# A change to a kernel

A Trainium2 kernel in Tile for eight cores. Each change is traced through the code before it is run; then its result is given, and at the end why.

## The inputs

From the reference program:

~~~python
D_MODEL = 1024
BATCH = 1
SEQ = 1024
DEPTH = 1
MIX_WIDTH = D_MODEL
SGU_WIDTH = MIX_WIDTH // 2
SGU_GROUPS = 8
SGU_GROUP_DIM = SGU_WIDTH // SGU_GROUPS
CHUNK = 128
DIFF_WIDTH = MIX_WIDTH - SGU_WIDTH
DIFF_HEADS = 4
DIFF_HEAD_DIM = DIFF_WIDTH // (2 * DIFF_HEADS)
DIFF_V_DIM = 2 * DIFF_HEAD_DIM
Q_BLOCK = 128
REL_BUCKETS = 32
REL_MAX_DIST = 128
PEER_HEADS = 8
PEER_N_KEYS = 128
PEER_EXPERTS = PEER_N_KEYS * PEER_N_KEYS
PEER_TOPK = 16
PEER_KEY_DIM = 256
PEER_HALF = PEER_KEY_DIM // 2
PEER_TOKEN_BLOCK = 128
IN_COLS = 2 * SGU_WIDTH + 3 * DIFF_WIDTH
N_ADA = 6
EPS = 1e-6
kernel_name = "hybrid_sgu_diffattn_peer_block"
_drawn_inputs = setup_float32
def setup_float32(seed: int = 0) -> dict:
    key = jax.random.key(0)
    ks = jax.random.split(key, 20)
    f32 = jnp.float32
    D = D_MODEL
    nrm = lambda k, shape, s: jax.random.normal(k, shape, f32) * s
    return {
        "x": nrm(ks[0], (BATCH, SEQ, D), 1.0),
        "c": nrm(ks[1], (BATCH, D), 1.0),
        "w_ada": nrm(ks[2], (DEPTH, D, N_ADA * D), 0.5 * D ** -0.5),
        "b_ada": nrm(ks[3], (DEPTH, N_ADA * D), 0.01),
        "norm_g": 1.0 + nrm(ks[4], (DEPTH, 4, D), 0.05),
        "w_in": nrm(ks[5], (DEPTH, D, IN_COLS), D ** -0.5),
        "sgu_ln_g": 1.0 + nrm(ks[6], (DEPTH, SGU_WIDTH), 0.05),
        "sgu_ln_b": nrm(ks[7], (DEPTH, SGU_WIDTH), 0.01),
        "sgu_w": nrm(ks[8], (DEPTH, SGU_GROUPS, CHUNK, CHUNK), CHUNK ** -0.5),
        "sgu_b": 1.0 + nrm(ks[9], (DEPTH, SGU_GROUPS, CHUNK), 0.1),
        "diff_lambda": nrm(ks[10], (DEPTH, 4, DIFF_HEAD_DIM), 0.1),
        "diff_subln_g": 1.0 + nrm(ks[11], (DEPTH, DIFF_V_DIM), 0.05),
        "rel_bias": nrm(ks[12], (REL_BUCKETS, DIFF_HEADS), 0.5),
        "w_out": nrm(ks[13], (DEPTH, MIX_WIDTH, D), MIX_WIDTH ** -0.5),
        "peer_w_query": nrm(ks[14], (DEPTH, D, PEER_HEADS * PEER_KEY_DIM), D ** -0.5),
        "peer_sub_keys": nrm(ks[15], (DEPTH, PEER_HEADS, 2, PEER_N_KEYS, PEER_HALF), PEER_HALF ** -0.5),
        "peer_u": nrm(ks[16], (DEPTH, PEER_EXPERTS, D), D ** -0.5),
        "peer_v": nrm(ks[17], (DEPTH, PEER_EXPERTS, D), D ** -0.5),
    }
def setup_float32(seed=0):
    import zlib
    import numpy as np
    out = dict(_drawn_inputs(seed))
    spreads = {}
    factors = {'sgu_ln_b': 5.417}
    for name, (base, spread) in spreads.items():
        noise = np.random.default_rng([zlib.crc32(name.encode()), seed]).standard_normal(out[name].shape)
        drawn = base * np.exp(spread * noise) if base else spread * noise
        out[name] = __import__('jax').numpy.asarray(drawn.astype(out[name].dtype))
    for name, factor in factors.items():
        out[name] = (out[name] * factor).astype(out[name].dtype)
    return out
def setup_inputs():
    return {k: jnp.asarray(v).astype(jnp.bfloat16) for k, v in setup_float32(0).items()}
~~~

## The kernel

This version passes the check below.

~~~python
import math
import numpy as np
import concourse.bass as bass
from concourse import mybir
F32 = mybir.dt.float32
F16 = mybir.dt.float16
BF16 = mybir.dt.bfloat16
U16 = mybir.dt.uint16
ALU = mybir.AluOpType
ACT = mybir.ActivationFunctionType
AX = mybir.AxisListType
ALL = ("core_a", "core_b", "hbm")
GROUPS = [list(range(8))]
EPS = 1e-6
MASKED = -60000.0
def input_shard_spec():
    return {
        "x": (None, ALL, None),
        "peer_u": (None, ALL, None),
        "peer_v": (None, ALL, None),
    }
def _bucket_onehot():
    n = np.maximum(np.arange(-1023, 1024), 0)
    nf = np.maximum(n, 1).astype(np.float32)
    large = 16 + (np.log(nf / np.float32(16)) / np.float32(math.log(8.0)) * np.float32(16)).astype(np.int32)
    b = np.where(n < 16, n, np.minimum(large, 31))
    e = np.zeros((33, 2048), np.float16)
    for i in range(2047):
        d = 1023 - i
        if d >= 0:
            e[b[d + 1023], i] = 1.0
        else:
            e[32, i] = 1.0
    return e
def kernel(tc, ins, outs):
    with tc.manual_schedule():
        _body(tc, ins, outs)
def _body(tc, ins, outs):
    nc = tc.nc
    V, S, P, PE, SY = nc.vector, nc.scalar, nc.gpsimd, nc.tensor, nc.sync
    pid = SY.partition_id()
    x_d = ins["x"][0]
    wada_d = ins["w_ada"][0]
    win_d = ins["w_in"][0]
    wout_d = ins["w_out"][0]
    wq_d = ins["peer_w_query"][0]
    sk_d = ins["peer_sub_keys"][0]
    u_d = ins["peer_u"][0]
    v_d = ins["peer_v"][0]
    out_d = outs[0][0]
    eye = np.eye(128, dtype=np.float16)
    c_eye = nc.inline_tensor(eye, name="c_eye")
    c_anti = nc.inline_tensor(np.ascontiguousarray(eye[::-1]), name="c_anti")
    c_bkt = nc.inline_tensor(_bucket_onehot(), name="c_bkt")
    c_tri = nc.inline_tensor(np.triu(np.ones((128, 128), np.float16)), name="c_tri")
    c_ind = nc.inline_tensor(np.kron(np.eye(8), np.ones((1, 64))).astype(np.float16), name="c_ind")
    lr_d = nc.dram_tensor("lr_scratch", [4, 1152], F16)
    gr_d = nc.dram_tensor("gr_scratch", [16, 128], F16)
    pool = tc.alloc_tile_pool(name="main", bufs=1)
    placed = []
    reserved = {}
    def T(shape, dt, name, a=0, b=99):
        size = 2 if dt in (F16, BF16, U16) else 4
        for n in shape[1:]:
            size *= n
        off = place(name, (size + 63) // 64 * 64, a, b)
        return pool.tile(shape, dt, name=name, tag=name, offset=off)
    def place(name, size, a, b):
        if name in reserved:
            return reserved[name]
        off = 0
        for o, e in sorted((o, o + z) for o, z, f, l in placed if f <= b and a <= l):
            if off + size <= o:
                break
            off = max(off, e)
        assert off + size <= 207 * 1024, (name, off, size)
        placed.append((off, size, a, b))
        return off
    K = 1024
    for n, z, f, l in (
        ("UT", 32 * K, 1, 9), ("wq", 32 * K, 3, 6), ("vsb", 32 * K, 7, 11), ("act", 32 * K, 6, 11), ("win", 24 * K, 0, 2), ("wing", 16 * K, 1, 3),
        ("grecv0", 8 * K, 8, 11), ("grecv1", 8 * K, 8, 11), ("grecv2", 8 * K, 8, 11), ("grecv3", 8 * K, 8, 11),
        ("h2all0", 8 * K, 5, 9), ("h2all1", 8 * K, 5, 9), ("gsend0", 8 * K, 8, 8), ("gsend1", 8 * K, 8, 8),
        ("oa0", 4 * K, 8, 8), ("oa1", 4 * K, 8, 8), ("ob0", 4 * K, 8, 8), ("ob1", 4 * K, 8, 8),
        ("grow", 4 * K, 0, 99), ("x1", 4 * K, 0, 99), ("junk", 2 * K, 0, 99), ("iot", 4 * K, 5, 8),
        ("wout", 16 * K, 0, 4), ("kall", 8 * K, 1, 3), ("vall", 8 * K, 1, 3),
    ):
        reserved[n] = place(n, z, f, l)
    ps = tc.alloc_tile_pool(name="ps", bufs=4, space=bass.MemoryType.PSUM)
    ps2 = tc.alloc_tile_pool(name="ps2", bufs=2, space=bass.MemoryType.PSUM)
    def bank(dt=F32, shape=(128, 512)):
        return ps.tile(list(shape), dt, name="bank", tag="bank")
    def bank2():
        return ps2.tile([128, 1024], F32, name="bank2", tag="bank2")
    warm = T([128, 8], F32, "warm", 0, 0)
    P.memset(warm[:], 0.0)
    smA = T([64, 128], BF16, "smA", 0, 0)
    P.memset(smA[:], 0.0)
    smB = T([64, 128], BF16, "smB", 0, 0)
    P.memset(smB[:], 0.0)
    rbx = T([33, 4], BF16, "rbx", 0, 2)
    P.memset(rbx[:], MASKED)
    mhalf = T([128, 8], F32, "mhalf")
    P.memset(mhalf[:], -0.5)
    ident = T([128, 128], F16, "ident")
    S.dma_start(out=ident[:], in_=c_eye[:])
    bada_v = ins["b_ada"][0].rearrange("(a b) -> a b", b=128)
    wada_v = wada_d.rearrange("(k p) n -> p k n", p=128)
    win_v = win_d.rearrange("(k p) n -> p k n", p=128)
    S.dma_start(out=smA[0:8, :], in_=ins["c"][0].rearrange("(a b) -> a b", b=128))
    wadaA = T([128, 8, 256], BF16, "wadaA", 0, 0)
    SY.dma_start(out=wadaA[:], in_=wada_v[:, :, bass.ds(pid * 256, 256)])
    SY.dma_start(out=smA[8:10, :], in_=bada_v[bass.ds(pid * 2, 2), :])
    xb = T([128, 1024], BF16, "xb", 0, 4)
    S.dma_start(out=xb[:], in_=x_d)
    S.dma_start(out=rbx[0:32, :], in_=ins["rel_bias"][:, :])
    ewin = T([33, 1152], F16, "ewin", 0, 2)
    SY.dma_start(out=ewin[:], in_=c_bkt[:, bass.ds((7 - pid) * 128, 1152)])
    P.dma_start(out=smB[8:40, :], in_=ins["norm_g"][0].rearrange("n (a b) -> (n a) b", b=128))
    P.dma_start(out=smB[46:47, :], in_=ins["diff_subln_g"][0:1, :])
    SY.dma_start(out=smB[42:46, :], in_=bada_v[bass.ds(pid * 4 + 16, 4), :])
    win = T([128, 8, 1536], BF16, "win", 0, 2)
    SY.dma_start(out=win[:, :, 512:1024], in_=win_v[:, :, 1536:2048])
    lamb = T([128, 256], BF16, "lamb", 0, 2)
    P.dma_start(out=lamb[:], in_=ins["diff_lambda"].rearrange("o a b -> o (a b)").broadcast_to([128, 256]))
    anti = T([128, 128], F16, "anti", 0, 3)
    P.dma_start(out=anti[:], in_=c_anti[:])
    sgub = T([8, 128], BF16, "sgub", 0, 3)
    P.dma_start(out=sgub[:], in_=ins["sgu_b"][0])
    ind8 = T([8, 512], F16, "ind8", 0, 3)
    P.dma_start(out=ind8[:], in_=c_ind[:])
    S.activation(warm[:], warm[:], ACT.Tanh)
    identb = T([128, 128], BF16, "identb")
    V.tensor_copy(identb[:], ident[:])
    junk = T([128, 1024], BF16, "junk")
    st = T([128, 16], F32, "st")
    def rstd_of(out, ms, w=1):
        P.tensor_scalar(out, ms, EPS, None, ALU.add)
        P.tensor_tensor(out, out, mhalf[:, 0:w], ALU.pow)
    tp = bank(BF16, (128, 1024))
    PE.transpose(tp[:, 0:64], smA[:], identb[0:64, 0:64])
    smt = T([128, 64], F32, "smt")
    cT = T([128, 16], F32, "cT", 0, 0)
    V.tensor_copy(cT[:], tp[:, 0:16])
    th = T([128, 8], F32, "th", 0, 0)
    S.activation(th[:], tp[:, 0:8], ACT.Tanh, scale=0.5)
    V.tensor_scalar(cT[:, 0:8], cT[:, 0:8], 0.5, None, ALU.mult)
    scT = T([128, 8], F16, "scT", 0, 4)
    V.scalar_tensor_tensor(scT[:], th[:], 1.0, cT[:, 0:8], ALU.add, ALU.mult)
    S.activation(junk[:], xb[:], ACT.Square, scale=1.0 / 32, accum_out=st[:, 0:1])
    def modulation(wa, n, name, bias, mark=None):
        mps = bank()
        for j in range(n):
            for k in range(8):
                PE.matmul(mps[:, j:j + 1], wa[:, k, j * 128:(j + 1) * 128], scT[:, k:k + 1], start=(k == 0), stop=(k == 7))
        mine = T([128, n], F32, name + "_mine", 0, 4)
        V.tensor_tensor(mine[:], mps[:, 0:n], bias, ALU.add)
        if mark is not None:
            V.tensor_copy(mark, mine[0:1, 0:2])
        every = T([128, 8, n], F32, name)
        with tc.collective(replica_groups=GROUPS, shared_outs=[every[:]], sems=1) as cc:
            inc = cc.remote_dma_broadcast_einops(every[:], mine[:], remote_sem=cc.sems[0], repeat="R p f -> S p R f")
            cc.wait_inc(cc.sems[0], inc, acquire=[every[:]])
        return every[:].rearrange("p r f -> p (r f)")
    def warmup(n):
        wb = bank()
        for _ in range(n):
            PE.matmul(wb[:], identb[:], xb[:, 0:512], start=True, stop=True)
    modA = modulation(wadaA, 2, "modA", cT[:, 8:10], win[0:1, 0, 1024:1026])
    SY.dma_start(out=win[:, :, 1024:1536], in_=win_v[:, :, 2048:2560])
    rbh = T([33, 4], F16, "rbh", 2, 2)
    V.tensor_copy(rbh[:], rbx[:])
    lrs = T([4, 1152], F16, "lrs", 2, 2)
    lb = [bank(), bank(), bank()]
    for j in range(3):
        PE.matmul(lb[j][0:4, 0:384], rbh[:], ewin[:, j * 384:j * 384 + 384], start=True, stop=True)
    V.tensor_copy(lrs[:, 0:384], lb[0][0:4, 0:384])
    S.copy(lrs[:, 384:768], lb[1][0:4, 0:384])
    V.tensor_copy(lrs[:, 768:1152], lb[2][0:4, 0:384])
    S.dma_start(out=lr_d[:, :], in_=lrs[:])
    S.dma_start(out=win[:, :, 0:512], in_=win_v[:, :, 1024:1536])
    tpb = bank(BF16, (128, 1024))
    PE.transpose(tpb[:, 0:64], smB[:], identb[0:64, 0:64])
    V.tensor_copy(smt[:], tpb[:, 0:64])
    ngT = smt[:, 8:40]
    rstd_of(st[:, 1:2], st[:, 0:1])
    dgx = T([128, 128], F16, "dgx", 0, 5)
    V.tensor_scalar(dgx[:], ident[:], st[:, 1:2], None, ALU.mult)
    tpx = [bank(), bank()]
    for k in range(8):
        PE.matmul(tpx[k // 4][:, k % 4 * 128:k % 4 * 128 + 128], xb[:, k * 128:(k + 1) * 128], dgx[:], start=True, stop=True)
    hk = T([128, 4, 1024], F16, "hk", 2, 3)
    SY.dma_start(out=hk[:], in_=bass.AP(lr_d, 0, [[1, 128], [1152, 4], [1, 1024]]))
    warmup(4)
    def scale_T(src, dst, a, b):
        for i in range(4):
            sl = slice(i * 128, i * 128 + 128)
            V.tensor_scalar(dst[0][:, i, :], src[0][:, sl], a[:, i:i + 1], b[:, i:i + 1], ALU.mult, ALU.add)
            S.activation(dst[1][:, i, :], src[1][:, sl], ACT.Identity, bias=b[:, 4 + i:5 + i], scale=a[:, 4 + i:5 + i])
    a1c = T([128, 8], F32, "a1c", 0, 1)
    V.scalar_tensor_tensor(a1c[:], modA[:, 8:16], 1.0, ngT[:, 0:8], ALU.add, ALU.mult)
    hT = [T([128, 4, 128], F16, f"hT{i}", 1, 3) for i in range(2)]
    scale_T(tpx, hT, a1c, modA[:, 0:8])
    qT = T([128, 2, 4, 128], F16, "qT", 1, 3)
    P.memset(qT[:], 0.0)
    kT = T([128, 512], F16, "kT", 1, 3)
    kb = bank()
    for h in range(4):
        for k in range(8):
            PE.matmul(kb[:, h * 128:(h + 1) * 128], win[:, k, 512 + h * 128:640 + h * 128], hT[k // 4][:, k % 4, :], start=(k == 0), stop=(k == 7))
    S.copy(kT[:], kb[:])
    vv = T([128, 512], F16, "vv", 1, 3)
    vb = bank()
    for k in range(8):
        PE.matmul(vb[:], hT[k // 4][:, k % 4, :], win[:, k, 1024:1536], start=(k == 0), stop=(k == 7))
    V.tensor_copy(vv[:], vb[:])
    lsum = T([128, 4], F32, "lsum", 2, 2)
    ljunk = T([128, 128], F32, "ljunk", 2, 2)
    for i in range(2):
        V.tensor_tensor(ljunk[:, 0:64], lamb[:, i * 128:i * 128 + 64], lamb[:, i * 128 + 64:i * 128 + 128], ALU.mult)
        V.tensor_reduce(lsum[:, i:i + 1], ljunk[:, 0:64], AX.X, ALU.add)
    S.activation(lsum[:, 2:4], lsum[:, 0:2], ACT.Exp)
    nlam = T([128, 1], F32, "nlam")
    V.scalar_tensor_tensor(nlam[:], lsum[:, 3:4], -0.2, lsum[:, 2:3], ALU.add, ALU.subtract)
    subg = T([128, 1], F32, "subg", 0, 4)
    V.tensor_scalar(subg[:], smt[:, 46:47], 0.8, None, ALU.mult)
    kall = T([128, 8, 512], F16, "kall", 1, 3)
    vall = T([128, 8, 512], F16, "vall", 1, 3)
    with tc.collective(replica_groups=GROUPS, shared_outs=[kall[:], vall[:]], sems=2) as cc:
        inc = cc.remote_dma_broadcast_einops(kall[:], kT[:], remote_sem=cc.sems[0], repeat="R p f -> S p R f")
        inc2 = cc.remote_dma_broadcast_einops(vall[:], vv[:], remote_sem=cc.sems[1], repeat="R p f -> S p R f")
        cc.wait_inc(cc.sems[0], inc, acquire=[kall[:]])
        cc.wait_inc(cc.sems[1], inc2, acquire=[vall[:]])
    qb = bank()
    for h in range(4):
        for k in range(8):
            PE.matmul(qb[:, h * 128:(h + 1) * 128], win[:, k, h * 128:128 + h * 128], hT[k // 4][:, k % 4, :], start=(k == 0), stop=(k == 7))
    for c in range(2):
        hp = slice(c * 64, c * 64 + 64)
        V.tensor_scalar(qT[hp, c], qb[hp, :].rearrange("p (h t) -> p h t", h=4), 0.125, None, ALU.mult)
    warmup(12)
    sguw = T([128, 8, 128], BF16, "sguw", 1, 3)
    tri = T([128, 128], F16, "tri", 1, 3)
    lnb = T([128, 2, 512], BF16, "lnb", 1, 3)
    wadaB = T([128, 8, 512], BF16, "wadaB", 1, 4)
    wout = T([128, 8, 1024], BF16, "wout", 0, 4)
    sk = T([128, 16, 128], BF16, "sk", 1, 6)
    uns = [T([128, 1024], BF16, f"un{i}", 3 if i < 4 else 5, 7) for i in range(8)]
    wq = T([128, 8, 2048], BF16, "wq", 3, 6)
    wq_v = wq_d.rearrange("(k p) n -> p k n", p=128)
    UT = T([128, 8, 2048], BF16, "UT", 1, 9)
    def load_u(et):
        SY.dma_start(out=uns[et % 8][:], in_=u_d[et * 128:(et + 1) * 128, :])
    def load_wq(n):
        SY.dma_start(out=wq[:, :, n * 512:(n + 1) * 512], in_=wq_v[:, :, n * 512:(n + 1) * 512])
    wing = T([128, 8, 1024], BF16, "wing", 1, 3)
    P.tensor_copy(wadaB[0:1, 0, 0:8], kall[0:1, 0, 0:8])
    SY.dma_start(out=wadaB[:], in_=wada_v[:, :, bass.ds(pid * 512 + 2048, 512)])
    SY.dma_start(out=wing[:], in_=win_v[:, :, 0:1024])
    SY.dma_start(out=sguw[:], in_=ins["sgu_w"][0].rearrange("g t s -> t g s"))
    SY.dma_start(out=tri[:], in_=c_tri[:])
    SY.dma_start(out=lnb[:, 0, :], in_=ins["sgu_ln_g"][0:1, :].broadcast_to([128, 512]))
    SY.dma_start(out=lnb[:, 1, :], in_=ins["sgu_ln_b"][0:1, :].broadcast_to([128, 512]))
    def later_loads():
        SY.dma_start(out=wout[:], in_=wout_d.rearrange("(k p) n -> p k n", p=128))
        SY.dma_start(out=sk[:], in_=sk_d.rearrange("h c n k -> (h c n) k").rearrange("(p j) k -> p j k", p=128))
        load_wq(0)
        for et in range(4):
            load_u(et)
        for n in range(1, 4):
            load_wq(n)
    def transpose_u(et, eng):
        tpu = bank(BF16, (128, 1024))
        un = uns[et % 8]
        for k in range(8):
            PE.transpose(tpu[:, k * 128:(k + 1) * 128], un[:, k * 128:(k + 1) * 128], identb[:])
        (V.tensor_copy if eng == "v" else S.copy)(UT[:, :, et * 128:(et + 1) * 128], tpu[:].rearrange("p (k e) -> p k e", k=8))
        if et < 8:
            load_u(et + 8)
    vg = T([128, 512], F32, "vg", 2, 3)
    ug = T([128, 512], F16, "ug", 2, 3)
    bs = T([128, 8], F32, "bs", 2, 3)
    vn = T([128, 512], F32, "vn", 2, 3)
    vln = T([128, 512], F16, "vln", 2, 3)
    wsT = T([128, 8, 128], F16, "wsT", 2, 3)
    ab = T([128, 1024], F16, "ab", 2, 4)
    abT = T([128, 8, 128], F16, "abT", 3, 4)
    zb = {}
    def sgu_in(i):
        if i == 0:
            zb[0] = bank2()
        c0 = (512, 0)[i]
        for k in range(8):
            PE.matmul(zb[0][:, i * 512:i * 512 + 512], hT[k // 4][:, k % 4, :], wing[:, k, c0:c0 + 512], start=(k == 0), stop=(k == 7))
        S.activation((vg, ug)[i][:], zb[0][:, i * 512:i * 512 + 512], ACT.Gelu_apprx_tanh)
    def sgu_norm():
        V.bn_stats(bs[:, 0:6], vg[:])
        V.bn_aggr(st[:, 2:4], bs[:, 0:6])
        rstd_of(st[:, 4:5], st[:, 3:4])
        V.scalar_tensor_tensor(vn[:], vg[:], st[:, 2:3], lnb[:, 0, :], ALU.subtract, ALU.mult)
    def sgu_norm2():
        V.scalar_tensor_tensor(vln[:], vn[:], st[:, 4:5], lnb[:, 1, :], ALU.mult, ALU.add)
    def sgu_w():
        tps = bank(BF16, (128, 1024))
        for g in range(8):
            PE.transpose(tps[:, g * 128:(g + 1) * 128], sguw[:, g, :], identb[:])
        V.tensor_tensor(wsT[:], tps[:].rearrange("p (g t) -> p g t", g=8), tri[:].unsqueeze(1).broadcast_to([128, 8, 128]), ALU.mult)
    def sgu_mix():
        mx = bank()
        PE.matmul(mx[:], sgub[:], ind8[:], start=True, stop=False)
        for g in range(8):
            PE.matmul(mx[:, g * 64:(g + 1) * 64], wsT[:, g, :], vln[:, g * 64:(g + 1) * 64], start=False, stop=(g == 7))
        V.tensor_tensor(ab[:, 0:512], mx[:], ug[:], ALU.mult)
    def sgu_T():
        tpg = bank(F16, (128, 1024))
        for k in range(4):
            PE.transpose(tpg[:, k * 128:(k + 1) * 128], ab[:, k * 128:(k + 1) * 128], ident[:])
        S.copy(abT[:, 0:4, :], tpg[:, 0:512].rearrange("p (k t) -> p k t", k=4))
    pp = [T([128, 1024], F16, f"pp{i}", 3, 3) for i in range(6)]
    dd = [T([128, 128], F16, f"dd{i}", 3, 3) for i in range(6)]
    aa = [T([128, 512], F16, f"aa{i}", 3, 3) for i in range(4)]
    nms = [T([128, 4], F32, f"nm{i}", 3, 3) for i in range(8)]
    so = T([128, 8], F32, "so", 3, 3)
    lbs = {}
    def logits(u):
        h, c = u // 2, u % 2
        lb2 = lbs[u] = bank2()
        for hf in range(2):
            sl = slice(hf * 512, hf * 512 + 512)
            PE.matmul(lb2[:, sl], anti[:], hk[:, h, sl], start=True, stop=False)
            PE.matmul(
                lb2[:, sl], qT[:, c, h, :], kall[:, hf * 4:hf * 4 + 4, h * 128:(h + 1) * 128],
                start=False, stop=True,
            )
        V.tensor_reduce(nms[u][:, 0:1], lb2[:], AX.X, ALU.max, negate=True)
        S.activation(pp[u % 6][:], lb2[:], ACT.Exp, bias=nms[u][:, 0:1], accum_out=nms[u][:, 1:2])
    def diag(u):
        nm, d = nms[u], dd[u % 6]
        V.reciprocal(nm[:, 2:3], nm[:, 1:2])
        if u % 2 == 0:
            V.tensor_scalar(d[:], ident[:], nm[:, 2:3], None, ALU.mult)
        else:
            V.tensor_scalar(d[:], ident[:], nm[:, 2:3], nlam[:, 0:1], ALU.mult, ALU.mult)
    obs_ = {}
    def combine(h, hf):
        at = bank()
        for b in range(4):
            j = hf * 4 + b
            for c in range(2):
                u = 2 * h + c
                PE.matmul(at[:, b * 128:(b + 1) * 128], pp[u % 6][:, j * 128:(j + 1) * 128], dd[u % 6][:], start=(c == 0), stop=(c == 1))
        ats = aa[(2 * h + hf) % 4]
        S.copy(ats[:], at[:])
    def pv(h):
        if h == 0:
            obs_[0] = bank()
        ob = obs_[0]
        for j in range(8):
            src = aa[(2 * h + j // 4) % 4]
            PE.matmul(
                ob[:, h * 128:(h + 1) * 128], src[:, (j % 4) * 128:(j % 4 + 1) * 128],
                vall[:, j, h * 128:(h + 1) * 128], start=(j == 0), stop=(j == 7),
            )
        S.activation(junk[:, h * 128:(h + 1) * 128], ob[:, h * 128:(h + 1) * 128], ACT.Square, scale=128.0 ** -0.5, accum_out=so[:, h:h + 1])
        rstd_of(so[:, 4 + h:5 + h], so[:, h:h + 1])
    def norm_head(h):
        V.tensor_scalar(ab[:, 512 + h * 128:640 + h * 128], obs_[0][:, h * 128:(h + 1) * 128], so[:, 4 + h:5 + h], None, ALU.mult)
    tpa = {}
    def head_T(h):
        if h == 0:
            tpa[0] = bank(F16, (128, 1024))
        k = 4 + h
        PE.transpose(tpa[0][:, k * 128:(k + 1) * 128], ab[:, k * 128:(k + 1) * 128], ident[:])
        S.activation(abT[:, k, :], tpa[0][:, k * 128:(k + 1) * 128], ACT.Copy, scale=subg[:, 0:1])
    skT = T([128, 16, 128], BF16, "skT", 1, 6)
    def keys_T(q):
        tpk = bank(BF16, (128, 1024))
        for k in range(8):
            PE.transpose(tpk[:, k * 128:(k + 1) * 128], sk[:, q * 8 + k, :], identb[:])
        V.tensor_copy(
            skT[:].rearrange("k c (m j) -> k j (c m)", j=16)[:, q * 8:q * 8 + 8],
            tpk[:].rearrange("p (j n) -> p j n", j=8))
    ones16 = T([128, 128], F16, "ones16", 3, 6)
    P.memset(ones16[:], 1.0)
    grow = T([128, 2, 1024], F16, "grow")
    gd = [T([128, 8, 128], F16, "gd0", 3, 4), T([128, 8, 128], F16, "gd1", 5, 6)]
    def gate_rows(i):
        for hf in range(2):
            gp = bank()
            PE.matmul(gp[:], ones16[:], gd[i][:, hf * 4:hf * 4 + 4, :], start=True, stop=True)
            S.copy(grow[:, i, hf * 512:hf * 512 + 512], gp[:])
    def combine_pair(h):
        combine(h, 0)
        combine(h, 1)
    def ymm(yb, ks, first, last):
        for k in ks:
            for n in range(2):
                PE.matmul(yb[n][:, 0:512], abT[:, k, :], wout[:, k, n * 512:(n + 1) * 512], start=(k == first), stop=(k == last))
    logits(0)
    logits(1)
    logits(2)
    modB = modulation(wadaB, 4, "modB", smt[:, 42:46], wout[0:1, 0, 0:2])
    later_loads()
    diag(0)
    logits(3)
    diag(1)
    logits(4)
    combine_pair(0)
    diag(2)
    logits(5)
    diag(3)
    pv(0)
    sgu_w()
    logits(6)
    combine_pair(1)
    diag(4)
    norm_head(0)
    logits(7)
    diag(5)
    pv(1)
    combine_pair(2)
    diag(6)
    diag(7)
    norm_head(1)
    sgu_in(0)
    sgu_norm()
    combine_pair(3)
    pv(2)
    sgu_in(1)
    head_T(0)
    head_T(1)
    pv(3)
    transpose_u(0, "v")
    a2c = T([128, 8], F32, "a2c", 3, 6)
    V.scalar_tensor_tensor(a2c[:], modB[:, 16:24], 1.0, ngT[:, 16:24], ALU.add, ALU.mult)
    gcol = T([128, 16], F16, "gcol", 3, 6)
    V.tensor_tensor(gcol[:, 0:8], modB[:, 0:8], ngT[:, 8:16], ALU.mult)
    V.tensor_tensor(gcol[:, 8:16], modB[:, 24:32], ngT[:, 24:32], ALU.mult)
    P.tensor_tensor(gd[0][:], ident[:].unsqueeze(1).broadcast_to([128, 8, 128]), gcol[:, 0:8].unsqueeze(2).broadcast_to([128, 8, 128]), ALU.mult)
    sgu_norm2()
    norm_head(2)
    sgu_mix()
    head_T(2)
    norm_head(3)
    sgu_T()
    gate_rows(0)
    head_T(3)
    yb = [bank2(), bank2()]
    ymm(yb, (4, 5, 6, 0, 1, 2, 3, 7), 4, 7)
    keys_T(0)
    yg = T([128, 1024], F32, "yg", 4, 4)
    x1 = T([128, 1024], F32, "x1")
    x1h = T([128, 1024], F16, "x1h", 4, 5)
    halves = [slice(0, 512), slice(512, 1024)]
    for n in range(2):
        S.activation(junk[:, halves[n]], yb[n][:, 0:512], ACT.Square, scale=1.0 / 32, accum_out=st[:, 5 + n:6 + n])
    for n in (1, 0):
        V.tensor_tensor(yg[:, halves[n]], yb[n][:, 0:512], grow[:, 0, halves[n]], ALU.mult)
    P.tensor_tensor(st[:, 6:7], st[:, 5:6], st[:, 6:7], ALU.add)
    rstd_of(st[:, 6:7], st[:, 6:7])
    transpose_u(1, "s")
    for n in range(2):
        sl = slice(n * 512, n * 512 + 512)
        V.scalar_tensor_tensor(x1[:, sl], yg[:, sl], st[:, 6:7], xb[:, sl], ALU.mult, ALU.add)
        S.activation(junk[:, sl], x1[:, sl], ACT.Square, scale=1.0 / 32, accum_out=st[:, 7 + n:8 + n])
    P.tensor_tensor(st[:, 7:8], st[:, 7:8], st[:, 8:9], ALU.add)
    rstd_of(st[:, 9:10], st[:, 7:8])
    V.tensor_copy(x1h[:], x1[:])
    keys_T(1)
    warmup(12)
    V.tensor_scalar(dgx[:], ident[:], st[:, 9:10], None, ALU.mult)
    tp2 = [bank(), bank()]
    for k in range(8):
        PE.matmul(tp2[k // 4][:, k % 4 * 128:k % 4 * 128 + 128], x1h[:, k * 128:(k + 1) * 128], dgx[:], start=True, stop=True)
    h2T = [T([128, 4, 128], F16, f"h2T{i}", 5, 6) for i in range(2)]
    scale_T(tp2, h2T, a2c, modB[:, 8:16])
    h2all = [T([128, 8, 512], F16, f"h2all{i}", 5, 9) for i in range(2)]
    with tc.collective(replica_groups=GROUPS, shared_outs=[t[:] for t in h2all], sems=2) as cc:
        incs = [
            cc.remote_dma_broadcast_einops(h2all[i][:], h2T[i][:].rearrange("p k t -> p (k t)"), remote_sem=cc.sems[i], repeat="R p f -> S p R f")
            for i in range(2)
        ]
        for i in range(2):
            cc.wait_inc(cc.sems[i], incs[i], acquire=[h2all[i][:]])
    TC = 16
    iot = T([128, 128, TC], F16, "iot", 5, 8)
    P.iota(iot[:], [[1, 128], [0, TC]], base=0, channel_multiplier=0, allow_small_or_imprecise_dtypes=True)
    iot16 = T([128, 16, 128], F16, "iot16", 5, 7)
    P.iota(iot16[:], [[1, 16], [0, 128]], base=0, channel_multiplier=0, allow_small_or_imprecise_dtypes=True)
    P.tensor_copy(uns[4][0:1, 0:8], h2T[0][0:1, 0, 0:8])
    for et in range(4, 8):
        load_u(et)
    qqT = T([128, 16, 128], F16, "qqT", 6, 6)
    sc = T([128, 16, 128], F32, "sc", 6, 7)
    qps = {}
    def query(q):
        qp = qps[q] = bank2()
        for i in range(4):
            hc = q * 4 + i
            for k in range(8):
                PE.matmul(qp[:, i * 128:(i + 1) * 128], wq[:, k, hc * 128:(hc + 1) * 128], h2T[k // 4][:, k % 4, :], start=(k == 0), stop=(k == 7))
        S.copy(qqT[:, q * 4:q * 4 + 4, :], qp[:, 0:512].rearrange("p (i t) -> p i t", i=4))
    def score(q):
        qp = qps[q]
        for i in range(4):
            hc = q * 4 + i
            PE.matmul(qp[:, 512 + i * 128:640 + i * 128], qqT[:, hc, :], skT[:, hc, :], start=True, stop=True)
        S.copy(sc[:, q * 4:q * 4 + 4, :], qp[:, 512:1024].rearrange("p (i t) -> p i t", i=4))
    P.tensor_tensor(gd[1][:], ident[:].unsqueeze(1).broadcast_to([128, 8, 128]), gcol[:, 8:16].unsqueeze(2).broadcast_to([128, 8, 128]), ALU.mult)
    query(0)
    transpose_u(2, "s")
    for q in range(4):
        if q < 3:
            query(q + 1)
        score(q)
    gate_rows(1)
    for et in range(3, 4):
        transpose_u(et, "s")
    act = T([128, 16, 4, 8, 32], BF16, "act", 6, 11)
    def unit(n):
        hh, et = n // 16, n % 16
        ub_ = bank()
        for k in range(8):
            PE.matmul(
                ub_[:], UT[:, k, et * 128:(et + 1) * 128],
                h2all[k // 4][:, :, k % 4 * 128 + hh * 64:k % 4 * 128 + hh * 64 + 64],
                start=(k == 0), stop=(k == 7),
            )
        S.activation(
            act[:, et, hh * 2:hh * 2 + 2].rearrange("p c r t -> p r c t"),
            ub_[:].rearrange("p (r c t) -> p r c t", r=8, c=2), ACT.Gelu_apprx_tanh,
        )
    def experts(lo, hi):
        for n in range(lo, hi):
            if 4 <= n + 1 < 16:
                transpose_u(n + 1, "s")
            unit(n)
    vsb = T([128, 16, 1024], BF16, "vsb", 7, 11)
    experts(0, 8)
    SY.dma_start(out=vsb[:], in_=v_d.rearrange("(t p) d -> p t d", p=128))
    experts(8, 11)
    NEG = -3.0e38
    s16 = T([128, 16, 16], F32, "s16", 6, 7)
    i16 = T([128, 16, 16], U16, "i16", 6, 7)
    srs = [T([128, 128], F32, f"sr{i}", 6, 7) for i in range(4)]
    def top16(vals, idxs, srcs, work):
        n = range(len(srcs))
        for i in n:
            V.max(vals[i][:, 0:8], srcs[i])
        for i in n:
            V.max_index(idxs[i][:, 0:8], vals[i][:, 0:8], srcs[i])
        for i in n:
            V.match_replace(work[i], vals[i][:, 0:8], srcs[i], NEG)
        for i in n:
            V.max(vals[i][:, 8:16], work[i])
        for i in n:
            V.max_index(idxs[i][:, 8:16], vals[i][:, 8:16], work[i])
    for hc in range(0, 16, 2):
        two = (hc, hc + 1)
        top16([s16[:, i] for i in two], [i16[:, i] for i in two], [sc[:, i, :] for i in two], [srs[i % 4][:] for i in two])
    i16f = T([128, 16, 16], F16, "i16f", 7, 7)
    V.tensor_copy(i16f[:], i16[:])
    s16v = s16[:].rearrange("p (h c) k -> p h c k", c=2)
    cand = T([128, 8, 112], F32, "cand", 7, 7)
    cA = cand[:, :, 0:64].rearrange("p h (a b) -> p h a b", a=4)
    cB = cand[:, :, 64:112].rearrange("p h (a b) -> p h a b", b=4)
    V.tensor_tensor(cA, s16v[:, :, 0, 0:4].unsqueeze(3).broadcast_to([128, 8, 4, 16]), s16v[:, :, 1, :].unsqueeze(2).broadcast_to([128, 8, 4, 16]), ALU.add)
    V.tensor_tensor(cB, s16v[:, :, 0, 4:16].unsqueeze(3).broadcast_to([128, 8, 12, 4]), s16v[:, :, 1, 0:4].unsqueeze(2).broadcast_to([128, 8, 12, 4]), ALU.add)
    t16 = T([128, 8, 16], F32, "t16", 7, 7)
    pos = T([128, 8, 16], U16, "pos", 7, 7)
    crs = [T([128, 112], F32, f"cr{i}", 7, 7) for i in range(4)]
    for h in range(0, 8, 2):
        two = (h, h + 1)
        top16([t16[:, i] for i in two], [pos[:, i] for i in two], [cand[:, i, :] for i in two], [crs[i % 4][:] for i in two])
    ge = T([128, 8, 16], F32, "ge", 7, 7)
    V.tensor_tensor(ge[:], t16[:], t16[:, :, 0:1].broadcast_to([128, 8, 16]), ALU.subtract)
    S.activation(ge[:], ge[:], ACT.Exp)
    experts(11, 14)
    pu = pos[:].rearrange("p h k -> p (h k)")
    dec = {n: T([128, 128], U16, n, 7, 7) for n in ("a1", "a2", "s4", "s2")}
    dcf = {n: T([128, 128], F16, n, 7, 7) for n in ("lt", "m1", "m2", "n1", "n2", "ra", "rb")}
    a1, a2, s4, s2 = (dec[n][:] for n in ("a1", "a2", "s4", "s2"))
    lt, m1, m2, n1, n2, ra, rb = (dcf[n][:] for n in ("lt", "m1", "m2", "n1", "n2", "ra", "rb"))
    V.tensor_scalar(a1, pu, 15, None, ALU.bitwise_and)
    V.tensor_scalar(a2, pu, 3, None, ALU.bitwise_and)
    V.tensor_scalar(s4, pu, 4, None, ALU.logical_shift_right)
    V.tensor_scalar(s2, pu, 2, None, ALU.logical_shift_right)
    V.tensor_scalar(lt, pu, 64.0, None, ALU.is_lt)
    V.tensor_tensor(m1, s4, s2, ALU.subtract)
    V.tensor_tensor(n1, a1, a2, ALU.subtract)
    V.scalar_tensor_tensor(m2, m1, 12.0, lt, ALU.add, ALU.mult)
    V.tensor_tensor(n2, n1, lt, ALU.mult)
    V.scalar_tensor_tensor(ra, s2, -12.0, m2, ALU.add, ALU.add)
    V.tensor_tensor(rb, n2, a2, ALU.add)
    i16v = i16f[:].rearrange("p (h c) k -> p h c k", c=2)
    isel = T([128, 2, 128], F16, "isel", 7, 7)
    eqs = [T([128, 16, 128], F16, f"eq{ci}", 7, 7) for ci in range(2)]
    for ci, src in ((0, ra), (1, rb)):
        V.tensor_tensor(eqs[ci][:], src.unsqueeze(1).broadcast_to([128, 16, 128]), iot16[:], ALU.is_equal)
    for ci, eng in ((0, P), (1, V)):
        e4 = eqs[ci][:].rearrange("p j (h k) -> p j h k", h=8)
        keys = i16v[:, :, ci, :].rearrange("p h j -> p j h").unsqueeze(3).broadcast_to([128, 16, 8, 16])
        eng.tensor_tensor(e4, e4, keys, ALU.mult)
    gs = T([128, 8], F32, "gs", 7, 7)
    V.tensor_reduce(gs[:], ge[:], AX.X, ALU.add)
    V.reciprocal(gs[:], gs[:])
    gate = T([128, 128], F16, "gate", 7, 7)
    V.tensor_tensor(gate[:].rearrange("p (h k) -> p h k", h=8), ge[:], gs[:].unsqueeze(2).broadcast_to([128, 8, 16]), ALU.mult)
    for ci in (1, 0):
        e = eqs[ci]
        for w in (8, 4, 2):
            V.tensor_tensor(e[:, 0:w], e[:, 0:w], e[:, w:2 * w], ALU.add)
        V.tensor_tensor(isel[:, ci, :], e[:, 0], e[:, 1], ALU.add)
    tpi = bank(F16, (128, 1024))
    PE.transpose(tpi[:, 0:128], isel[:, 0, :], ident[:])
    PE.transpose(tpi[:, 128:256], isel[:, 1, :], ident[:])
    PE.transpose(tpi[:, 256:384], gate[:], ident[:])
    pT = T([128, 3, 128], F16, "pT", 7, 8)
    V.tensor_copy(pT[:], tpi[:, 0:384].rearrange("p (a t) -> p a t", a=3))
    grecv = [T([128, 8, 16, 32], F16, f"grecv{i}", 8, 11) for i in range(4)]
    gsend = [T([128, 8, 16, 32], F16, f"gsend{i}", 8, 8) for i in range(2)]
    oas = [T([128, 128, TC], F16, f"oa{i}", 8, 8) for i in range(2)]
    obs = [T([128, 128, TC], F16, f"ob{i}", 8, 8) for i in range(2)]
    def gates(j):
        pc, tcn = j // 2, j % 2
        gsn = gsend[pc % 2]
        t0 = j * TC
        oa, obb = oas[tcn], obs[tcn]
        V.tensor_tensor(oa[:], pT[:, 0, t0:t0 + TC].unsqueeze(1).broadcast_to([128, 128, TC]), iot[:], ALU.is_equal)
        V.tensor_tensor(obb[:], pT[:, 1, t0:t0 + TC].unsqueeze(1).broadcast_to([128, 128, TC]), iot[:], ALU.is_equal)
        V.tensor_tensor(obb[:], pT[:, 2, t0:t0 + TC].unsqueeze(1).broadcast_to([128, 128, TC]), obb[:], ALU.mult)
        for q in range(2):
            gbk = bank2()
            for i in range(8):
                PE.matmul(gbk[:, i * 128:(i + 1) * 128], obb[:, :, q * 8 + i], oa[:, :, q * 8 + i], start=True, stop=True)
            tl = tcn * TC + q * 8
            S.copy(
                gsn[:, :, :, tl:tl + 8].rearrange("p r i t -> p (r i) t"),
                gbk[:].rearrange("p (t i) -> p i t", t=8),
            )
        if tcn == 1:
            with tc.collective(replica_groups=GROUPS, shared_outs=[grecv[pc][:]], sems=1) as cc:
                inc = cc.remote_dma_broadcast_einops(
                    grecv[pc][:].rearrange("p r i t -> p r (i t)"), gsn[:].rearrange("p r i t -> p r (i t)"),
                    remote_sem=cc.sems[0], rearrange="R p S f -> S p R f")
                cc.wait_inc(cc.sems[0], inc, acquire=[grecv[pc][:]])
    after = {15 + 3 * j // 2: j for j in range(8)}
    for n in range(14, 32):
        experts(n, n + 1)
        if n in after:
            gates(after[n])
    for pc in range(4):
        for e in range(0, 16, 8):
            V.tensor_tensor(act[:, e:e + 8, pc], act[:, e:e + 8, pc], grecv[pc][:].rearrange("p r i t -> p i r t")[:, e:e + 8], ALU.mult)
    yT = T([128, 8, 128], BF16, "yT", 10, 12)
    P.memset(yT[:], 0.0)
    cuts = [(0, 0, 8), (1, 0, 8), (2, 0, 8), (3, 0, 6), (3, 6, 8)]
    ysend = [T([128, 8, 32 * (c[2] - c[1])], BF16, f"ysend{i}", 10, 12) for i, c in enumerate(cuts)]
    yrecv = [T([128, 8, 32 * (c[2] - c[1])], BF16, f"yrecv{i}", 10, 12) for i, c in enumerate(cuts)]
    yg2 = T([128, 1024], F32, "yg2", 10, 12)
    xo = [T([128, 512], BF16, f"xo{n}", 10, 12) for n in range(2)]
    xall = [T([128, 8, 512], BF16, f"xall{n}", 10, 12) for n in range(2)]
    s3 = T([128, 8], F32, "s3", 10, 12)
    yrow = {}
    def vgroup(pc, dch):
        vb_ = bank()
        for et in range(16):
            PE.matmul(vb_[:, 0:256], vsb[:, et, dch * 128:(dch + 1) * 128], act[:, et, pc], start=(et == 0), stop=(et == 15))
        e = pc + (pc == 3 and dch >= 6)
        dl = dch - cuts[e][1]
        S.copy(ysend[e][:, :, dl * 32:dl * 32 + 32], vb_[:, 0:256].rearrange("p (r t) -> p r t", r=8))
    def exchange(e):
        pc, lo, hi = cuts[e]
        with tc.collective(replica_groups=GROUPS, shared_outs=[yrecv[e][:]], sems=1) as cc:
            inc = cc.remote_dma_broadcast_einops(yrecv[e][:], ysend[e][:], remote_sem=cc.sems[0], rearrange="R p S f -> S p R f")
            cc.wait_inc(cc.sems[0], inc, acquire=[yrecv[e][:]])
        with nc.allow_low_precision("sum of eight partial outputs, kept in fp32 inside"):
            V.tensor_reduce(
                yT[:, lo:hi, pc * 32:pc * 32 + 32],
                yrecv[e][:].rearrange("p r (d t) -> p d t r", d=hi - lo), AX.X, ALU.add)
    out_v = out_d.rearrange("(r c p) d -> c p r d", r=8, c=4)
    def rows(e):
        pc, lo, hi = cuts[e]
        if lo == 0:
            yrow[pc] = bank2()
        yr = yrow[pc]
        pr = slice(pc * 32, pc * 32 + 32)
        sl = slice(lo * 128, hi * 128)
        for d in range(lo, hi):
            PE.matmul(yr[:, d * 128:(d + 1) * 128], yT[:, d, :], identb[:], start=True, stop=True)
        ss = s3[pr, 0:1] if lo == 0 else s3[pr, 1:2]
        S.activation(junk[pr, sl], yr[pr, sl], ACT.Square, scale=1.0 / 32, accum_out=ss)
        V.tensor_tensor(yg2[pr, sl], yr[pr, sl], grow[pr, 1, sl], ALU.mult)
        if hi < 8:
            return
        if lo > 0:
            P.tensor_tensor(s3[pr, 0:1], s3[pr, 0:1], s3[pr, 1:2], ALU.add)
        P.tensor_scalar(s3[pr, 2:3], s3[pr, 0:1], EPS, None, ALU.add)
        P.tensor_tensor(s3[pr, 3:4], s3[pr, 2:3], mhalf[pr, 0:1], ALU.pow)
        halves = [slice(0, 512), slice(512, 1024)]
        for n, h in enumerate(halves):
            V.scalar_tensor_tensor(xo[n][pr, :], yg2[pr, h], s3[pr, 3:4], x1[pr, h], ALU.mult, ALU.add)
        with tc.collective(replica_groups=GROUPS, shared_outs=[t[pr] for t in xall], sems=2) as cc:
            incs = [cc.remote_dma_broadcast_einops(xall[n][pr], xo[n][pr, :], remote_sem=cc.sems[n], repeat="R p f -> S p R f") for n in range(2)]
            for n in range(2):
                cc.wait_inc(cc.sems[n], incs[n], acquire=[xall[n][pr]])
        for n, h in enumerate(halves):
            SY.dma_start(out=out_v[pc][:, :, h], in_=xall[n][pr])
    done = {7: 0, 15: 1, 23: 2, 29: 3, 31: 4}
    for g in range(32):
        vgroup(g // 8, g % 8)
        if g in (10, 18, 26):
            rows(g // 8 - 1)
        if g in done:
            exchange(done[g])
    rows(3)
    rows(4)
    for pl in (ps2, ps, pool):
        pl.release()
~~~

## The check

Each version is built for the chip and then run in the instruction-level simulator with its race detector on. The run must end, and the outputs must be finite and agree with the reference within bounds. A version can fail by a data race, a semaphore race, a deadlock, NaN or inf, wrong values, a read of memory that it has not written, or a refusal by the build. The simulator fills memory that was never written with NaN and refuses most reads of bytes that still belong to an earlier tile. Tile gives a tile its slot at its first write; tiles of one tag take their slots in the order in which the code first writes them, while other ready work may be reordered; a deadlock over slots is found when the kernel is built.

## Change 1, to the kernel above

~~~diff
--- before.py
+++ after.py
@@ -6,6 +6,7 @@
 F16 = mybir.dt.float16
 BF16 = mybir.dt.bfloat16
 U16 = mybir.dt.uint16
+I32 = mybir.dt.int32
 ALU = mybir.AluOpType
 ACT = mybir.ActivationFunctionType
 AX = mybir.AxisListType
@@ -54,6 +55,8 @@
     c_bkt = nc.inline_tensor(_bucket_onehot(), name="c_bkt")
     c_tri = nc.inline_tensor(np.triu(np.ones((128, 128), np.float16)), name="c_tri")
     c_ind = nc.inline_tensor(np.kron(np.eye(8), np.ones((1, 64))).astype(np.float16), name="c_ind")
+    msk = (np.arange(128)[:, None] // 32 == np.arange(16)[None, :] % 8 // 2).astype(np.float32)
+    c_msk = nc.inline_tensor(msk, name="c_msk")
     lr_d = nc.dram_tensor("lr_scratch", [4, 1152], F16)
     gr_d = nc.dram_tensor("gr_scratch", [16, 128], F16)
     pool = tc.alloc_tile_pool(name="main", bufs=1)
@@ -245,38 +248,38 @@
     wadaB = T([128, 8, 512], BF16, "wadaB", 1, 4)
     wout = T([128, 8, 1024], BF16, "wout", 0, 4)
     sk = T([128, 16, 128], BF16, "sk", 1, 6)
-    uns = [T([128, 1024], BF16, f"un{i}", 3 if i < 4 else 5, 7) for i in range(8)]
+    uns = [T([128, 8, 256], BF16, f"un{i}", 3 if i < 2 else 5, 7) for i in range(4)]
     wq = T([128, 8, 2048], BF16, "wq", 3, 6)
-    wq_v = wq_d.rearrange("(k p) n -> p k n", p=128)
-    UT = T([128, 8, 2048], BF16, "UT", 1, 9)
-    def load_u(et):
-        SY.dma_start(out=uns[et % 8][:], in_=u_d[et * 128:(et + 1) * 128, :])
-    def load_wq(n):
-        SY.dma_start(out=wq[:, :, n * 512:(n + 1) * 512], in_=wq_v[:, :, n * 512:(n + 1) * 512])
+    UT = T([128, 16, 4, 128, 2], BF16, "UT", 1, 9)
+    def load_u(g):
+        for a in range(4):
+            SY.dma_start(
+                out=uns[g % 4][a * 32:a * 32 + 32],
+                in_=u_d[g * 256:(g + 1) * 256, a * 256:(a + 1) * 256].rearrange("(m l) d -> l m d", l=32))
+    def load_wq(a):
+        SY.dma_start(
+            out=wq[a * 32:a * 32 + 32].rearrange("l (b r) n -> l b (r n)", b=4),
+            in_=wq_d[a * 256:(a + 1) * 256].rearrange("(b l r) n -> l b (r n)", b=4, l=32))
+    def transpose_u(et):
+        src = uns[et // 2 % 4][:, et % 2 * 4:et % 2 * 4 + 4, :].bitcast(I32).rearrange("p m (b l) -> p m b l", b=4)
+        dst = UT[:, et].rearrange("p b e r -> p (b e r)").bitcast(I32).rearrange("p (b m l) -> p m b l", b=4, m=4)
+        V.transpose(dst, src)
     wing = T([128, 8, 1024], BF16, "wing", 1, 3)
     P.tensor_copy(wadaB[0:1, 0, 0:8], kall[0:1, 0, 0:8])
     SY.dma_start(out=wadaB[:], in_=wada_v[:, :, bass.ds(pid * 512 + 2048, 512)])
-    SY.dma_start(out=wing[:], in_=win_v[:, :, 0:1024])
     SY.dma_start(out=sguw[:], in_=ins["sgu_w"][0].rearrange("g t s -> t g s"))
     SY.dma_start(out=tri[:], in_=c_tri[:])
-    SY.dma_start(out=lnb[:, 0, :], in_=ins["sgu_ln_g"][0:1, :].broadcast_to([128, 512]))
-    SY.dma_start(out=lnb[:, 1, :], in_=ins["sgu_ln_b"][0:1, :].broadcast_to([128, 512]))
     def later_loads():
+        SY.dma_start(out=wing[:, :, 512:1024], in_=win_v[:, :, 512:1024])
+        SY.dma_start(out=wing[:, :, 0:512], in_=win_v[:, :, 0:512])
+        SY.dma_start(out=lnb[:, 0, :], in_=ins["sgu_ln_g"][0:1, :].broadcast_to([128, 512]))
+        SY.dma_start(out=lnb[:, 1, :], in_=ins["sgu_ln_b"][0:1, :].broadcast_to([128, 512]))
         SY.dma_start(out=wout[:], in_=wout_d.rearrange("(k p) n -> p k n", p=128))
         SY.dma_start(out=sk[:], in_=sk_d.rearrange("h c n k -> (h c n) k").rearrange("(p j) k -> p j k", p=128))
-        load_wq(0)
-        for et in range(4):
-            load_u(et)
-        for n in range(1, 4):
+        for n in range(4):
             load_wq(n)
-    def transpose_u(et, eng):
-        tpu = bank(BF16, (128, 1024))
-        un = uns[et % 8]
-        for k in range(8):
-            PE.transpose(tpu[:, k * 128:(k + 1) * 128], un[:, k * 128:(k + 1) * 128], identb[:])
-        (V.tensor_copy if eng == "v" else S.copy)(UT[:, :, et * 128:(et + 1) * 128], tpu[:].rearrange("p (k e) -> p k e", k=8))
-        if et < 8:
-            load_u(et + 8)
+        for g in range(2):
+            load_u(g)
     vg = T([128, 512], F32, "vg", 2, 3)
     ug = T([128, 512], F16, "ug", 2, 3)
     bs = T([128, 8], F32, "bs", 2, 3)
@@ -380,6 +383,13 @@
         V.tensor_copy(
             skT[:].rearrange("k c (m j) -> k j (c m)", j=16)[:, q * 8:q * 8 + 8],
             tpk[:].rearrange("p (j n) -> p j n", j=8))
+    selr = T([128, 4, 128], F32, "selr", 2, 4)
+    for q in range(4):
+        P.tensor_copy(
+            selr[:, q].rearrange("p (a l) -> p a l", a=4),
+            ident[:, q // 2 * 64:q // 2 * 64 + 64].rearrange("p (l r) -> p r l", r=2)[:, q % 2].unsqueeze(1).broadcast_to([128, 4, 32]))
+    kmask = T([128, 16], F32, "kmask", 2, 4)
+    SY.dma_start(out=kmask[:], in_=c_msk[:])
     ones16 = T([128, 128], F16, "ones16", 3, 6)
     P.memset(ones16[:], 1.0)
     grow = T([128, 2, 1024], F16, "grow")
@@ -399,10 +409,10 @@
     logits(0)
     logits(1)
     logits(2)
-    modB = modulation(wadaB, 4, "modB", smt[:, 42:46], wout[0:1, 0, 0:2])
-    later_loads()
     diag(0)
     logits(3)
+    modB = modulation(wadaB, 4, "modB", smt[:, 42:46], wing[0:1, 0, 512:514])
+    later_loads()
     diag(1)
     logits(4)
     combine_pair(0)
@@ -422,35 +432,46 @@
     diag(6)
     diag(7)
     norm_head(1)
+    asc = T([128, 2, 8], F32, "asc", 3, 6)
+    V.scalar_tensor_tensor(asc[:, 0, :], modB[:, 16:24], 1.0, ngT[:, 16:24], ALU.add, ALU.mult)
+    V.tensor_copy(asc[:, 1, :], modB[:, 8:16])
+    gcol = T([128, 16], F16, "gcol", 3, 6)
+    V.tensor_tensor(gcol[:, 0:8], modB[:, 0:8], ngT[:, 8:16], ALU.mult)
+    V.tensor_tensor(gcol[:, 8:16], modB[:, 24:32], ngT[:, 24:32], ALU.mult)
     sgu_in(0)
     sgu_norm()
     combine_pair(3)
     pv(2)
+    P.tensor_tensor(gd[0][:], ident[:].unsqueeze(1).broadcast_to([128, 8, 128]), gcol[:, 0:8].unsqueeze(2).broadcast_to([128, 8, 128]), ALU.mult)
     sgu_in(1)
+    sgu_norm2()
+    norm_head(2)
     head_T(0)
     head_T(1)
     pv(3)
-    transpose_u(0, "v")
-    a2c = T([128, 8], F32, "a2c", 3, 6)
-    V.scalar_tensor_tensor(a2c[:], modB[:, 16:24], 1.0, ngT[:, 16:24], ALU.add, ALU.mult)
-    gcol = T([128, 16], F16, "gcol", 3, 6)
-    V.tensor_tensor(gcol[:, 0:8], modB[:, 0:8], ngT[:, 8:16], ALU.mult)
-    V.tensor_tensor(gcol[:, 8:16], modB[:, 24:32], ngT[:, 24:32], ALU.mult)
-    P.tensor_tensor(gd[0][:], ident[:].unsqueeze(1).broadcast_to([128, 8, 128]), gcol[:, 0:8].unsqueeze(2).broadcast_to([128, 8, 128]), ALU.mult)
-    sgu_norm2()
-    norm_head(2)
     sgu_mix()
     head_T(2)
     norm_head(3)
     sgu_T()
+    pb = bank()
+    for q in range(4):
+        PE.matmul(
+            pb[:, q * 16:q * 16 + 16], selr[:, q], asc[:].rearrange("p v k -> p (v k)"), start=True, stop=True)
+    pmx = T([128, 4, 16], F32, "pmx", 3, 6)
+    V.tensor_tensor(pmx[:], pb[:, 0:64].rearrange("p (q v) -> p q v", q=4), kmask[:].unsqueeze(1).broadcast_to([128, 4, 16]), ALU.mult)
+    a2p = T([128, 2, 8], F32, "a2p", 3, 6)
+    for v in range(2):
+        V.tensor_reduce(
+            a2p[:, v].rearrange("p (h u) -> p u h", h=2), pmx[:, :, v * 8:v * 8 + 8].rearrange("p u (a h) -> p u h a", h=2), AX.X, ALU.add)
     gate_rows(0)
+    yb = [bank2(), bank2()]
+    ymm(yb, (4, 5, 0, 1, 2, 3, 6), 4, 7)
     head_T(3)
-    yb = [bank2(), bank2()]
-    ymm(yb, (4, 5, 6, 0, 1, 2, 3, 7), 4, 7)
+    ymm(yb, (7,), 4, 7)
     keys_T(0)
     yg = T([128, 1024], F32, "yg", 4, 4)
     x1 = T([128, 1024], F32, "x1")
-    x1h = T([128, 1024], F16, "x1h", 4, 5)
+    x1h = [T([128, 4, 128], F16, f"x1h{i}", 4, 5) for i in range(2)]
     halves = [slice(0, 512), slice(512, 1024)]
     for n in range(2):
         S.activation(junk[:, halves[n]], yb[n][:, 0:512], ACT.Square, scale=1.0 / 32, accum_out=st[:, 5 + n:6 + n])
@@ -458,22 +479,26 @@
         V.tensor_tensor(yg[:, halves[n]], yb[n][:, 0:512], grow[:, 0, halves[n]], ALU.mult)
     P.tensor_tensor(st[:, 6:7], st[:, 5:6], st[:, 6:7], ALU.add)
     rstd_of(st[:, 6:7], st[:, 6:7])
-    transpose_u(1, "s")
     for n in range(2):
         sl = slice(n * 512, n * 512 + 512)
         V.scalar_tensor_tensor(x1[:, sl], yg[:, sl], st[:, 6:7], xb[:, sl], ALU.mult, ALU.add)
         S.activation(junk[:, sl], x1[:, sl], ACT.Square, scale=1.0 / 32, accum_out=st[:, 7 + n:8 + n])
     P.tensor_tensor(st[:, 7:8], st[:, 7:8], st[:, 8:9], ALU.add)
     rstd_of(st[:, 9:10], st[:, 7:8])
-    V.tensor_copy(x1h[:], x1[:])
+    for i, copy in ((0, V.tensor_copy), (1, S.copy)):
+        copy(
+            x1h[i][:].rearrange("p b (a l) -> p a b l", a=4),
+            x1[:].rearrange("p (a b l r) -> p r a b l", a=4, b=4, l=32)[:, i])
     keys_T(1)
     warmup(12)
     V.tensor_scalar(dgx[:], ident[:], st[:, 9:10], None, ALU.mult)
     tp2 = [bank(), bank()]
     for k in range(8):
-        PE.matmul(tp2[k // 4][:, k % 4 * 128:k % 4 * 128 + 128], x1h[:, k * 128:(k + 1) * 128], dgx[:], start=True, stop=True)
+        PE.matmul(tp2[k // 4][:, k % 4 * 128:k % 4 * 128 + 128], x1h[k % 2][:, k // 2, :], dgx[:], start=True, stop=True)
     h2T = [T([128, 4, 128], F16, f"h2T{i}", 5, 6) for i in range(2)]
-    scale_T(tp2, h2T, a2c, modB[:, 8:16])
+    scale_T(tp2, h2T, a2p[:, 0], a2p[:, 1])
+    for et in range(4):
+        transpose_u(et)
     h2all = [T([128, 8, 512], F16, f"h2all{i}", 5, 9) for i in range(2)]
     with tc.collective(replica_groups=GROUPS, shared_outs=[t[:] for t in h2all], sems=2) as cc:
         incs = [
@@ -487,9 +512,9 @@
     P.iota(iot[:], [[1, 128], [0, TC]], base=0, channel_multiplier=0, allow_small_or_imprecise_dtypes=True)
     iot16 = T([128, 16, 128], F16, "iot16", 5, 7)
     P.iota(iot16[:], [[1, 16], [0, 128]], base=0, channel_multiplier=0, allow_small_or_imprecise_dtypes=True)
-    P.tensor_copy(uns[4][0:1, 0:8], h2T[0][0:1, 0, 0:8])
-    for et in range(4, 8):
-        load_u(et)
+    P.tensor_copy(uns[2][0:1, 0, 0:8], h2T[0][0:1, 0, 0:8])
+    for g in range(2, 6):
+        load_u(g)
     qqT = T([128, 16, 128], F16, "qqT", 6, 6)
     sc = T([128, 16, 128], F32, "sc", 6, 7)
     qps = {}
@@ -508,21 +533,18 @@
         S.copy(sc[:, q * 4:q * 4 + 4, :], qp[:, 512:1024].rearrange("p (i t) -> p i t", i=4))
     P.tensor_tensor(gd[1][:], ident[:].unsqueeze(1).broadcast_to([128, 8, 128]), gcol[:, 8:16].unsqueeze(2).broadcast_to([128, 8, 128]), ALU.mult)
     query(0)
-    transpose_u(2, "s")
     for q in range(4):
         if q < 3:
             query(q + 1)
         score(q)
     gate_rows(1)
-    for et in range(3, 4):
-        transpose_u(et, "s")
     act = T([128, 16, 4, 8, 32], BF16, "act", 6, 11)
     def unit(n):
         hh, et = n // 16, n % 16
         ub_ = bank()
         for k in range(8):
             PE.matmul(
-                ub_[:], UT[:, k, et * 128:(et + 1) * 128],
+                ub_[:], UT[:, et, k // 2, :, k % 2],
                 h2all[k // 4][:, :, k % 4 * 128 + hh * 64:k % 4 * 128 + hh * 64 + 64],
                 start=(k == 0), stop=(k == 7),
             )
@@ -532,10 +554,10 @@
         )
     def experts(lo, hi):
         for n in range(lo, hi):
-            if 4 <= n + 1 < 16:
-                transpose_u(n + 1, "s")
             unit(n)
     vsb = T([128, 16, 1024], BF16, "vsb", 7, 11)
+    for g in range(6, 8):
+        load_u(g)
     experts(0, 8)
     SY.dma_start(out=vsb[:], in_=v_d.rearrange("(t p) d -> p t d", p=128))
     experts(8, 11)
@@ -557,6 +579,9 @@
             V.max_index(idxs[i][:, 8:16], vals[i][:, 8:16], work[i])
     for hc in range(0, 16, 2):
         two = (hc, hc + 1)
+        if hc in (2, 4, 6):
+            for et in range(hc * 2, hc * 2 + 4):
+                transpose_u(et)
         top16([s16[:, i] for i in two], [i16[:, i] for i in two], [sc[:, i, :] for i in two], [srs[i % 4][:] for i in two])
     i16f = T([128, 16, 16], F16, "i16f", 7, 7)
     V.tensor_copy(i16f[:], i16[:])
~~~

### Trace

1. Hunks in order.
- Adds `I32` and the constant `c_msk` [128,16].
- `uns` goes from eight [128,1024] tiles to four [128,8,256], the same 16 KiB. `UT` becomes [128,16,4,128,2], still 32 KiB.
- `load_u`, `load_wq` and `transpose_u` are rewritten. The transpose moves from PE, PSUM and ScalarE to VectorE, and no longer issues a load itself.
- The `wing` and `lnb` loads move into `later_loads`.
- `selr` and `kmask` are added. `modB` moves after `logits(3)` with a new mark.
- `asc`, `pb`, `pmx` and `a2p` replace `a2c`. `head_T(3)` moves into the middle of `ymm`.
- `x1h` is split in two, and `transpose_u(0..3)` follows `scale_T`.
- `load_u(2..5)` is issued after that, and `load_u(6..7)` just before `experts(0, 8)`.
- `experts` loses its `transpose_u(n + 1, "s")`. `transpose_u(4..15)` appears inside the first `top16` loop.

2. Feature order. `load_u` puts column a*256 + c of row m*32+l at partition a*32+l, position (m, c). As int32 pairs, c = b*64 + 2*l' + r. A 32x32 block transpose within partition block a gives partition a*32+l', expert m*32+l, chunk b, half r. `dst` has the order `(b m l)` over int32, so `UT[:, et, k // 2, :, k % 2]` holds feature a*256 + b*64 + 2*l' + r with k = 2b+r. `load_wq` maps row (b l r) of block a to `wq[a*32+l, 2b+r]`, the same order. `x1h[k % 2][:, k // 2, :]` supplies the same features. The three operands agree.

3. Are `a2p` values in that order too? `selr[:, q]` picks source partition p = (q//2)*64 + 2l + q%2 and repeats it over the four a. Column k of `asc` is feature k*128+p, so a = k//2 and b = 2*(k%2) + q//2. `kmask` keeps k%8//2 equal to the output partition's a. The reduction over a writes index h*4+q, which is 2b+r for b = 2h+q//2 and r = q%2. It matches for q=0,h=0 (index 0), q=3,h=0 (b=1,r=1, index 3) and q=3,h=1 (b=3,r=1, index 7).

4. Legality of the new operands. `selr` and `asc` are both F32 in SBUF, and the product goes to PSUM. `pmx` has one PSUM input, `pb`, and one SBUF input, so the one-PSUM-input limit holds. GpSimd writes `selr` from `ident`, both in SBUF. The Trainium skill gives the VectorE transpose as independent 32x32 blocks, SBUF to SBUF, which step 2 uses. It does not say whether int32 in this 4-D form is accepted; that stays a small doubt.

5. `modB`'s mark. `wing[0:1, 0, 512:514]` is written by VectorE, then the `wing[:, :, 512:1024]` load covers it, and `sgu_in` comes later. The `wing[:, :, 0:512]` and `lnb` loads also precede their readers in code. Nothing is lost by this move.

6. Does `ymm` read `abT` early? The first call uses 4, 5, 0, 1, 2, 3, 6. `head_T(0..2)` and `sgu_T` are written before it, and `head_T(3)` fills slot 7 before `ymm(yb, (7,), 4, 7)`. The first and last flags fall on k=4 and k=7. `head_T(3)` writes the `tpa` bank, another tile, so it does not disturb the open sum in `yb`.

7. PSUM slots around `gate_rows(0)`. After `tpa`, the former code first-writes `tpu`, `mx`, `tpg`, then `gp`; the new code has `mx`, `tpg`, `pb`, then `gp`. `tpa` stays live past `gate_rows(0)`, but `obs_[0]` had its last read in `norm_head(3)`, and `mx`, `tpg` and `pb` have readers already issued. So a slot other than `tpa`'s can come free without a later PE instruction, and no cycle is visible.

8. Who writes `UT` before `unit` reads it? The list of writers is short:
- `for et in range(4): transpose_u(et)` after `scale_T` writes et 0 to 3.
- `if hc in (2, 4, 6): for et in range(hc * 2, hc * 2 + 4)` writes 4..7, 8..11 and 12..15.

Readers in code order: `experts(0, 8)` runs n = 0..7, with et = n % 16. Trips 0 to 3 read et 0..3, written. Trip 4 reads `UT[:, 4, ...]`. The second list of writers stands after `experts(8, 11)`, inside the `top16` loop, so no instruction before trip 4 has written et 4. The removed line `if 4 <= n + 1 < 16: transpose_u(n + 1, "s")` had been that writer, issued one trip ahead.

9. Could the later transpose still serve trip 4? Tile's dependencies follow the access history in code order. A reader that comes first gives the later VectorE write a write-after-read edge, so `transpose_u(4)` waits for `unit(4)`, not the reverse. PE has no wait on that transpose. Trips 5 to 7, and 8 to 10 in `experts(8, 11)`, have the same shape.

10. What is in those bytes? Each et takes 4*128*2*2 = 2048 bytes, so et 4 is UT bytes 8192..10239. `UT` is the first reserved buffer, at offset 0, live 1 to 9. Only tiles with lifetime (0,0) can have used it before: `warm`, `smA`, `smB`, `wadaA` (4096 bytes), `cT`, `th`, in all under 5 KiB from offset 0. Bytes 8192 and up appear never written. The matmul of trip 4 therefore reads the NaN fill.

11. The `uns` ring. `load_u(2..5)` fills tiles 2, 3, 0, 1; 0 and 1 were read by `transpose_u(0..3)` before. `load_u(6)` and `load_u(7)` then write tiles 2 and 3 before `transpose_u(4..7)` in code. Groups 2 and 3 are overwritten unread, so et 4 to 7 would be built from rows 1536..2047 instead of 512..1023. This is a second fault, of wrong values, met later; trips 20 to 23 would use it.

12. Weighing. The layout permutation is consistent and the sync moves close. The read of `UT` et 4 to 10 ahead of its writers is certain on every schedule, since code order fixes it. It comes before the overwritten `uns` groups matter. The symptom could also be labelled NaN, but the root and first meeting is a read of unwritten memory. A refusal of the int32 transpose by the build is the lesser alternative. The forecast is a failure by an unwritten read at `unit(4)`.

Verdict before the run: it reads memory that it has not written, or goes out of bounds (chance of passing: 4 in 100).

### Result

The version read memory that it had not written, or went out of bounds.

~~~text
concourse.bass_interp.WorkerFailure: Worker process crashed during simulation: 1 (exit code 1), 2 (exit code 1), 3 (exit code 1), 4 (exit code 1), 5 (exit code 1), 6 (exit code 1), 7 (exit code 1), 8 (exit code 1)
Worker 1 raised RuntimeError: Attempt to read data for sbuf tensor UT_360 (id: 56) accessed memory that's uninitialized
(The other workers' errors are in this exception's `raised`, and on stderr.)
~~~

## Trying a fix

Steps 8 to 10 found it: the uninitialized `UT_360` that worker 1 names, and all eight workers crash alike, is `UT`, likely at `unit(4)`. The transposes must precede `experts(0, 8)` in code. Step 11's overwrite needs `load_u(6)` and `load_u(7)` after `transpose_u(4..7)`.

~~~diff
--- before.py
+++ after.py
@@ -557,9 +557,4 @@
             unit(n)
     vsb = T([128, 16, 1024], BF16, "vsb", 7, 11)
-    for g in range(6, 8):
-        load_u(g)
-    experts(0, 8)
-    SY.dma_start(out=vsb[:], in_=v_d.rearrange("(t p) d -> p t d", p=128))
-    experts(8, 11)
     NEG = -3.0e38
     s16 = T([128, 16, 16], F32, "s16", 6, 7)
@@ -583,5 +578,11 @@
             for et in range(hc * 2, hc * 2 + 4):
                 transpose_u(et)
+        if hc == 2:
+            for g in range(6, 8):
+                load_u(g)
         top16([s16[:, i] for i in two], [i16[:, i] for i in two], [sc[:, i, :] for i in two], [srs[i % 4][:] for i in two])
+    experts(0, 8)
+    SY.dma_start(out=vsb[:], in_=v_d.rearrange("(t p) d -> p t d", p=128))
+    experts(8, 11)
     i16f = T([128, 16, 16], F16, "i16f", 7, 7)
     V.tensor_copy(i16f[:], i16[:])
~~~

All sixteen slices of `UT` are now written in code before `unit(0)`, and each `uns` tile is transposed before its next load. VectorE keeps its own order and up to the end of the `top16` loop needs nothing from `unit`, so no wait cycle appears. No `T` call with an unreserved place changes its order, so the offsets stay. The remaining risk is a hidden fault in the permuted layout, in the modulation selection or in the strided matmul read, none of which a finished run has yet confirmed. Chance of passing: 85 in 100.

The patched version passed the check.

The run confirms that with the experts' first calls behind the `top16` loop the reads find written bytes; the patched version was not run on a chip. It cures the fault and gives up no part of the change. Moving the two loads was not tested alone. "The transposes must precede `experts(0, 8)`" is too wide: of the late ones only et 4 to 7 must, while et 8 to 10 must precede `experts(8, 11)`. "All eight workers crash alike" rests on equal exit codes; only worker 1's error is printed.

## Why change 1 failed

The rule that decides it comes from the code and the message: a read waits only for writes that stand before it in code order, and the simulator refuses a plain matmul's read, like `unit`'s of `UT`, of bytes that nothing has written. Before the change, `transpose_u(n + 1, "s")` inside `experts` kept each block from et 4 on one trip ahead of its first unit. A chip would be harmed too: code order alone makes the PE multiply stale SBUF contents, giving wrong `act` values (not run).

The trace in hindsight. Step 8 decided it, by listing the writers of `UT` beside the units; step 9 rightly gave the later transpose no power to help, and step 10's sum of earlier tiles recounts to 4800 bytes. The result settles that the read is refused outright as uninitialized instead of surfacing as NaN, the alternative left open in step 12. The message names the tensor and not the trip, so `unit(4)` rests on step 8's lists. Step 4's doubt about the int32 transpose is settled for build and simulator, since the patched version keeps it. Step 11's second fault stood in the failing code, though no run showed it; the patched version lacks it.

To carry over. When a producer is taken out of a consumer loop and placed elsewhere, list which blocks each remaining call writes and compare them, in code order, with the blocks each consumer trip reads; do the same for ring slots that are reloaded.
